# A change to a kernel

A Trainium2 kernel in raw Bass. Each change is traced through the code before it is run; then its result is given, and at the end why.

## The inputs

From the reference program:

~~~python
D_MODEL = 1024
BATCH = 1
SEQ = 128
DEPTH = 2
DEC_BATCH = 1
DEC_SEQ = 256
PAST_LEN = 128
GRID_W = 64
N_HEADS = 8
N_KV_HEADS = 2
HEAD_DIM = 64
ATTN_W = N_HEADS * HEAD_DIM
KV_W = N_KV_HEADS * HEAD_DIM
POOL_WINDOWS = (2, 4, 8, 16)
POOL_GROUPS = len(POOL_WINDOWS)
POOL_GROUP_W = 128
POOL_W = POOL_GROUPS * POOL_GROUP_W
A_IN_W = ATTN_W + 2 * KV_W + POOL_W
MIX_W = ATTN_W + POOL_W
CONV_W = D_MODEL
CONV_K = 3
PEER_HEADS = 8
PEER_NKEYS = 128
PEER_EXPERTS = PEER_NKEYS * PEER_NKEYS
PEER_TOPK = 16
PEER_DK = 128
PEER_BLOCK = 128
Q_BLOCK = 128
ROPE_THETA = 10000.0
N_ATTN_LAYERS = (DEPTH + 1) // 2
N_CONV_LAYERS = DEPTH // 2
EPS = 1e-6
kernel_name = "hybrid_diffusion_attn_pool_conv_peer_step"
_drawn_inputs = setup_inputs
def setup_inputs(seed: int = 0) -> dict:
    key = jax.random.key(seed)
    ks = jax.random.split(key, 24)
    def nrm(k, shape, s):
        return jax.random.normal(k, shape, jnp.float32) * s
    D = D_MODEL
    return {
        "x_prompt": nrm(ks[0], (BATCH, SEQ, D), 1.0),
        "x_sample": nrm(ks[1], (DEC_BATCH, DEC_SEQ, D), 1.0),
        "cache_k": nrm(ks[2], (DEC_BATCH, N_ATTN_LAYERS, PAST_LEN, N_KV_HEADS, HEAD_DIM), 1.0),
        "cache_v": nrm(ks[3], (DEC_BATCH, N_ATTN_LAYERS, PAST_LEN, N_KV_HEADS, HEAD_DIM), 1.0),
        "c": nrm(ks[4], (DEC_BATCH, D), 1.0),
        "c_ctx": nrm(ks[5], (D,), 1.0),
        "mod_w": nrm(ks[6], (DEPTH, D, 6 * D), 0.5 * D ** -0.5),
        "mod_b": nrm(ks[7], (DEPTH, 6 * D), 0.02),
        "norm1_g": 1.0 + nrm(ks[8], (DEPTH, D), 0.02),
        "norm2_g": 1.0 + nrm(ks[9], (DEPTH, D), 0.02),
        "a_in_w": nrm(ks[10], (N_ATTN_LAYERS, D, A_IN_W), D ** -0.5),
        "a_out_w": nrm(ks[11], (N_ATTN_LAYERS, MIX_W, D), MIX_W ** -0.5),
        "q_norm_g": 1.0 + nrm(ks[12], (N_ATTN_LAYERS, HEAD_DIM), 0.02),
        "k_norm_g": 1.0 + nrm(ks[13], (N_ATTN_LAYERS, HEAD_DIM), 0.02),
        "pool_w": nrm(ks[14], (N_ATTN_LAYERS, POOL_GROUPS, POOL_GROUP_W, POOL_GROUP_W), POOL_GROUP_W ** -0.5),
        "pool_scale": 0.5 + nrm(ks[15], (N_ATTN_LAYERS, POOL_W), 0.1),
        "c_in_w": nrm(ks[16], (N_CONV_LAYERS, D, 3 * CONV_W), D ** -0.5),
        "c_conv_w": nrm(ks[17], (N_CONV_LAYERS, CONV_K, CONV_W), CONV_K ** -0.5),
        "c_out_w": nrm(ks[18], (N_CONV_LAYERS, CONV_W, D), CONV_W ** -0.5),
        "peer_wq": nrm(ks[19], (DEPTH, D, PEER_HEADS * 2 * PEER_DK), D ** -0.5),
        "peer_subkeys": nrm(ks[20], (DEPTH, 2, PEER_NKEYS, PEER_DK), PEER_DK ** -0.5),
        "peer_u": nrm(ks[21], (DEPTH, PEER_EXPERTS, D), D ** -0.5),
        "peer_v": nrm(ks[22], (DEPTH, PEER_EXPERTS, D), 0.5),
        "final_g": 1.0 + nrm(ks[23], (D,), 0.02),
    }
def setup_inputs(seed=0):
    import zlib
    import numpy as np
    out = dict(_drawn_inputs(seed))
    spreads = {}
    factors = {'cache_k': 3.857,
     'cache_v': 3.38,
     'norm1_g': 2.959,
     'norm2_g': 3.024,
     'q_norm_g': 8.0,
     'k_norm_g': 2.819,
     'final_g': 2.918}
    for name, (base, spread) in spreads.items():
        noise = np.random.default_rng([zlib.crc32(name.encode()), seed]).standard_normal(out[name].shape)
        drawn = base * np.exp(spread * noise) if base else spread * noise
        out[name] = __import__('jax').numpy.asarray(drawn.astype(out[name].dtype))
    for name, factor in factors.items():
        out[name] = (out[name] * factor).astype(out[name].dtype)
    return out
~~~

## The kernel

This version passes the check below. Parts that the changes do not touch are left out, as marked.

~~~python
import concourse.bass as bass
from concourse import mybir
from contextlib import ExitStack, contextmanager
F32 = mybir.dt.float32
F32R = mybir.dt.float32r
BF16 = mybir.dt.bfloat16
U32 = mybir.dt.uint32
ALU = mybir.AluOpType
ACT = mybir.ActivationFunctionType
AX = mybir.AxisListType
P = 128
D = 1024
KC = D // P
NPROMPT, NSAMPLE = 128, 256
T = NPROMPT + NSAMPLE
# ... lines 16 to 23 left out
R_QG, R_KG, R_PS, R_CW = 0, 1, 2, 6
# ... lines 25 to 27 left out
STAGES = (("q", 4, 2), ("kvp", 6, 1), ("a_out", 8, 2), ("wq0", 16, 1), ("v0", 128, 1),
          ("c_in", 24, 1), ("c_out", 8, 1), ("wq1", 16, 1), ("v1", 128, 1))
UNIT0, FILLED0, PROJ0, DMAS = {}, {}, {}, {}
_u = _f = _p = 0
for _name, _n, _d in STAGES:
    UNIT0[_name], FILLED0[_name], PROJ0[_name], DMAS[_name] = _u, _f, _p, 16 * _d
# ... lines 34 to 37 left out
COUNT = {s[0]: s[1] for s in STAGES}
MODB = 256
SEGB = D // MODB
MODSEGS = 6
EARLY = 2
# ... lines 43 to 48 left out
class Steps:
# ... lines 50 to 60 left out
    def loop(self, turns, per):
        n0 = self.n
        with self.eng.Fori(0, turns) as i:
            self.extra = i * per
            yield i
            self.extra = 0
        assert self.n - n0 == per, (self.n - n0, per)
        self.n = n0 + turns * per
class Marks:
# ... lines 70 to 75 left out
    def wait(self, eng, name):
        eng.wait_ge(self.sem, self.names.index(name) + 1)
def build_step(nc, x_prompt, x_sample, cache_k, cache_v, c, c_ctx, mod_w, mod_b, norm1_g, norm2_g,
# ... lines 79 to 83 left out
    with ctx:
# ... lines 85 to 89 left out
        HH = sb("HH", [P, KC, T], F32R)
        HL = sb("HL", [P, KC, T], F32R)
        RAW = sb("RAW", [P, 2, D])
        WHI = [sb(f"WHI{i}", [P, D], F32R) for i in range(2)]
        WLO = [sb(f"WLO{i}", [P, D], F32R) for i in range(2)]
# ... lines 95 to 139 left out
        Z = ar(0, 10, T)
# ... lines 141 to 161 left out
        QT = ar(0, 16, T)
# ... lines 163 to 184 left out
        PS = ctx.enter_context(nc.psum_tensor("PS", [P, 8, 512], F32))
# ... lines 186 to 199 left out
        s_mrow = sem("s_mrow")
# ... lines 201 to 206 left out
        s_hhi, s_hlo = sem("s_hhi"), sem("s_hlo")
        raw_in = [sem(f"raw_in{i}") for i in range(2)]
        s_hi = sem("s_hi")
        s_lo = sem("s_lo")
        s_unit = sem("s_unit")
        s_ev = sem("s_ev")
# ... lines 213 to 241 left out
        s_yt, s_ytr, s_ye = sem("s_yt"), sem("s_ytr"), sem("s_ye")
        s_out = sem("s_out")
        s_free = sem("s_free")
# ... lines 245 to 264 stand in the diff
            return x.rearrange("p (m c) -> p c m", c=KC)
        block = ctx.enter_context(nc.Block())
        def s_tiles(eng, first, count, step):
            with eng.Fori(first // 2, (first + count) // 2) as i:
# ... lines 269 to 271 left out
        def filled(stage, pair):
            return FILLED0[stage] + DMAS[stage] * (pair + 1)
        @block.sync
        def _(sp):
# ... lines 276 to 278 left out
            cols = [(R_N1, norm1_g.rearrange("l (p k) -> p l k", k=KC)),
# ... lines 280 to 283 left out
            for at, src in cols:
                n = KC * src.shape[1]
                sp.dma_start(VT[:, at:at + n].rearrange("p (l k) -> p l k", k=KC), src).then_inc(s_vec, 16)
            rows = [(R_PS, pool_scale.rearrange("l (k p) -> (l k) p", p=P)),
                    (R_CW, c_conv_w.rearrange("l w (k p) -> (l w k) p", p=P))]
            for at, src in rows:
# ... lines 290 to 296 left out
            def load_mod(l, b, k):
                sp.dma_start(MODR[:, k, :, :], mod_w[l, :, bass.ds(b * MODB, MODB)]
                             .rearrange("(p k) m -> p k m", k=KC)).then_inc(mod_in[k], 16)
            for k in range(2):
                load_mod(0, k, k)
# ... lines 302 to 307 left out
            with sp.Fori(1, EARLY * SEGB // 2 + 1) as i:
                for k in range(2):
                    slot_free(s_mrow, 2 * i - 1 + k)
                    load_mod(0, 2 * i + k, k)
            def unit_free(n):
                slot_free(s_lo, n + 1)
            w_in = a_in_w[0, :, :]
            for u in range(COUNT["q"]):
                n = UNIT0["q"] + u
                unit_free(n)
                dst = RAW[:, n % 2, :].rearrange("p (k m) -> p k m", k=KC)
                for j in range(2):
                    h0 = 64 * (4 * j + u)
                    sp.dma_start(dst[:, :, 64 * j:64 * j + 64],
                                 w_in[:, h0:h0 + 64].rearrange("(p k) m -> p k m", k=KC)).then_inc(raw_in[n % 2], 16)
            def load_units(stage, w, m0, first=0):
                with sp.Fori(first // 2, COUNT[stage] // 2) as i:
                    for k in range(2):
                        unit_free(UNIT0[stage] + 2 * i + k)
# ... lines 327 to 335 left out
            sp.wait_ge(s_hlo, KC)
# ... lines 337 to 340 left out
            def load_a_out(u):
                unit_free(UNIT0["a_out"] + u)
                for j in range(2):
                    r = 64 * u + 256 * j if u < 4 else 128 * u + 64 * j
                    sp.dma_start(RAW[64 * j:64 * j + 64, u % 2, :], w_o[r:r + 64, :]).then_inc(raw_in[u % 2], 16)
            for u in range(2):
                load_a_out(u)
            for b in range(EARLY * SEGB + 2, MODSEGS * SEGB):
                sp.wait_ge(s_mrow, b - 1)
                load_mod(0, b, b % 2)
            for u in range(2, KC):
                load_a_out(u)
            def load_u(l, t, k):
                for a in range(4):
                    sp.dma_start(URAW[32 * a:32 * a + 32, k, :, :],
                                 peer_u[l, bass.ds(t * P, P), 256 * a:256 * a + 256].rearrange("(b e) m -> e b m", e=32))\
                        .then_inc(u_in[k], 16)
            def load_v(l, t, k):
                unit_free(UNIT0[f"v{l}"] + t)
# ... lines 360 to 374 left out
            for l in range(LAYERS):
                if l:
                    wc = c_in_w[0, :, :]
                    with sp.Fori(0, 4) as i:
                        for q in range(6):
                            unit_free(UNIT0["c_in"] + 6 * i + q)
# ... lines 381 to 384 left out
                    with sp.Fori(0, KC // 2) as i:
                        for k in range(2):
                            unit_free(UNIT0["c_out"] + 2 * i + k)
                            sp.dma_start(RAW[:, k, :], c_out_w[0, bass.ds((2 * i + k) * P, P), :]).then_inc(raw_in[k], 16)
                load_units(f"wq{l}", peer_wq[l, :, :], 0)
# ... lines 390 to 395 left out
                if l == 0:
                    for k in range(2):
                        sp.wait_ge(s_mrow, MODSEGS * SEGB - 1 + k)
                        load_mod(1, k, k)
# ... lines 400 to 403 left out
                for tile in range(TT):
# ... lines 405 to 408 left out
                    if l == 0:
                        pairs = MODSEGS * SEGB // 2
                        part = pairs // TT
                        with sp.Fori(tile * part + 1, min((tile + 1) * part + 1, pairs)) as i:
                            for k in range(2):
                                slot_free(s_mrow, 2 * pairs + 2 * i - 1 + k)
                                load_mod(1, 2 * i + k, k)
                for tile in range(TT):
# ... lines 417 to 419 left out
                    def store_step(i, k):
                        n = P // PIECES
                        first = (2 * i + k - at) * n
                        sp.dma_start(GD[l, bass.ds(first, n), :, tile * P:(tile + 1) * P].rearrange("i p t -> p i t"),
                                     STAGE[:, bass.ds(first, n), :]).then_inc(s_gst, 16)
# ... lines 425 to 439 left out
                with sp.Fori(1, P // 2) as i:
# ... lines 441 to 451 left out
        def _(pool):
            own = Steps(pool, s_pool)
            pool.memset(MEAN1[:, :], 1.0 / D).then_inc(s_cst, 16)
            pool.wait_ge(s_ev, 2 + 10)
            pool.wait_ge(s_att, 16 * 6)
            pool.wait_ge(s_hlo, KC)
            own.do(pool.memset(XPAD, 0.0))
            pads = ((8, 0, NPROMPT), (8 + NPROMPT + 16, NPROMPT, NSAMPLE))
            for g, win in enumerate(WINDOWS):
                zg = Z[:, 6 + g, :]
# ... lines 462 to 479 left out
            with pool.Fori(0, LAYERS * P // 2) as i:
# ... lines 481 to 484 left out
        def _(act):
            own = Steps(act, s_acts)
            nc.scalar.sem_inc(s_ev, 2)
# ... lines 488 to 493 left out
            def mod(l, first, last):
                with act.Fori(first, last) as i:
                    for q in range(SEGB):
                        act.wait_ge(s_mrow, SEGB * (MODSEGS * l + i) + q + 1)
                        nc.scalar.activation(MROW[:, q * MODB:(q + 1) * MODB], PS[0:2, 5 + q % 2, 0:MODB], ACT.Copy)\
                            .then_inc(s_mev, 1)
                    act.wait_ge(s_mtr, MODSEGS * l + i + 1)
                    nc.scalar.activation(MODT[:, l, bass.ds(KC * i, KC), :],
                                         PS[:, 7, 0:2 * KC].rearrange("p (a b) -> p a b", b=2), ACT.Copy).then_inc(s_mod, 1)
            def late_mod(b, bank):
                act.wait_ge(s_mrow, b + 1)
                q = b % SEGB
                nc.scalar.activation(MROW[:, q * MODB:(q + 1) * MODB], PS[0:2, bank, 0:MODB], ACT.Copy).then_inc(s_mev, 1)
                if q == SEGB - 1:
                    i = b // SEGB
                    act.wait_ge(s_mtr, i + 1)
                    nc.scalar.activation(MODT[:, 0, KC * i:KC * (i + 1), :],
                                         PS[:, bank + 1, 0:2 * KC].rearrange("p (a b) -> p a b", b=2), ACT.Copy).then_inc(s_mod, 1)
            mod(0, 0, EARLY)
            act.wait_ge(s_init, 2)
            nc.scalar.activation(SKT[:, :, :].rearrange("p a b -> p (a b)"), PS[:, 4, :], ACT.Copy).then_inc(s_act0, 1)
            def norm(n):
# ... lines 516 to 528 left out
                    return
                for k in range(KC):
                    act.wait_ge(s_t1, q0 := KC * n + k + 1)
                    for t0, m, cnd in SEGS:
# ... lines 533 to 538 stand in the diff
                if stage in ("a_out", "c_out"):
                    nc.scalar.activation(WHI[k][:, :].rearrange("p (c m) -> p c m", c=KC), chunk_view(RAW[:, k, :]), ACT.Copy)\
# ... lines 541 to 554 stand in the diff
                    evacuate(2 * i, 0)
                hi(NEXT[stage], 0, 0)
                if evacuate:
                    evacuate(2 * i + 1, 1)
            def to_view(view, stage, first):
                def evacuate(u, k):
                    act.wait_ge(s_unit, UNIT0[stage] + u + 3)
                    nc.scalar.activation(view[:, bass.ds(first + u, 1), :].rearrange("p a t -> p (a t)"),
# ... lines 563 to 570 stand in the diff
            mdve.wait(act, "var")
            mact.mark("root", nc.scalar.activation(ZS[:, :, :], VAR[:, :, :], ACT.Abs_reciprocal_sqrt))
            mpe.wait(act, "kv")
            mact.mark("kpast", nc.scalar.activation(KALL[:, NSAMPLE:T], PS[:, 7, 0:P], ACT.Copy))
            mact.mark("vtok", nc.scalar.activation(VTOK[:, :, :], PS[:, 7, P:512].rearrange("p (a b) -> p a b", a=3), ACT.Copy))
            for b in LATE0:
                late_mod(b, 0)
            mpe.wait(act, "ktok")
            mact.mark("ktok", nc.scalar.activation(KTOK, PS[:, 0, 0:P], ACT.Copy))
# ... lines 580 to 599 stand in the diff
                mpe.wait(act, f"pw{g}")
                mact.mark(f"ph{g}", nc.scalar.activation(HH[:, 4 + g, :], PS[:, g, 0:T], ACT.Copy,
                                                         scale=VT[:, R_PS + g:R_PS + g + 1]))
# ... lines 603 to 618 stand in the diff
                    if tile:
                        act.wait_ge(s_l1, g)
                    nc.scalar.activation(SC[:, :, :].rearrange("p (a b) c -> p a (b c)", a=4), PS[:, 3:7, :], ACT.Copy)\
                        .then_inc(s_scc, 1)
# ... lines 623 to 634 left out
                def gates(tile, turn, group):
                    act.wait_ge(s_gm, 4 + 32 * (TT * l + tile) + 4 * turn + group + 1)
                    nc.scalar.activation(STAGE[:, :, bass.ds(16 * turn + 4 * group, 4)].rearrange("p i t -> p t i"),
# ... lines 638 to 645 left out
                for tile in range(TT):
# ... lines 647 to 659 left out
                    cols = slice(tile * P, tile * P + P)
                    nc.scalar.activation(IT1[:, cols], PS[:, 7, 0:P], ACT.Copy)
                    nc.scalar.activation(IT2[:, cols], PS[:, 7, P:2 * P], ACT.Copy).then_inc(s_pte, 1)
                for tile in range(TT):
                    if tile:
                        act.wait_ge(s_gst, 16 * PIECES * (TT * l + tile))
                    with act.Fori(0, TURNS) as i:
# ... lines 667 to 677 left out
                def w_hi(i, k):
                    t = 2 * i + k
                    act.wait_ge(s_w, P * l + t + 1)
                    act.wait_ge(s_unit, UNIT0[f"v{l}"] + t + 1)
# ... lines 682 to 684 left out
                with act.Fori(0, P // 2 - 1) as i:
                    w_hi(i, 1)
                    hi(v, i, 1)
                    w_hi(i + 1, 0)
                    hi(v, i + 1, 0)
                w_hi(P // 2 - 1, 1)
                hi(v, P // 2 - 1, 1)
                if l == 0:
                    hi("c_in", 0, 0)
                act.wait_ge(s_unit, UNIT0[v] + P + 2)
# ... lines 695 to 703 left out
        def _(pe):
            nc.tensor.sem_inc(s_unit, 2)
# ... lines 706 to 721 left out
            def mod(l, first, last):
                with pe.Fori(first, last) as i:
                    row = MODSEGS * l + i
                    for q in range(SEGB):
                        pe.wait_ge(mod_in[q % 2], 8 * SEGB * row + 16 * (q // 2 + 1))
                        if q >= 2:
                            pe.wait_ge(s_mev, SEGB * row + q - 1)
# ... lines 729 to 731 left out
                        ins.then_inc(s_mrow, 1)
                    pe.wait_ge(s_mod, row + 1)
                    pe.wait_ge(s_mev, SEGB * (row + 1))
# ... lines 735 to 738 left out
            def late_mod(b, bank):
                q = b % SEGB
                pe.wait_ge(mod_in[b % 2], 16 * (b // 2 + 1))
                pe.wait_ge(s_mev, b)
                for kc in range(KC):
                    ins = nc.tensor.matmul(PS[0:2, bank, 0:MODB], COND[:, kc, :], MODR[:, b % 2, kc, :],
                                           start=kc == 0, stop=kc == KC - 1)
                ins.then_inc(s_mrow, 1)
                if q == SEGB - 1:
                    row = b // SEGB
                    pe.wait_ge(s_mod, row + 1)
                    pe.wait_ge(s_mev, b + 1)
                    for m in range(KC):
                        ins = nc.tensor.matmul(PS[:, bank + 1, 2 * m:2 * m + 2], chunk_view(MROW[:, :])[:, m, :], IDENT[0:2, 0:2],
                                               start=True, stop=True)
                    ins.then_inc(s_mtr, 1)
            def late_mod_left(b):
                pe.wait_ge(s_mev, b + 1)
                pe.wait_ge(s_mod, 1 + (b + 1) // SEGB)
            mod(0, 0, EARLY)
            def norm(n):
                for k in range(KC):
# ... lines 761 to 768 stand in the diff
                        pe.wait_ge(s_ev, PROJ0[stage] + u + 1)
                        for k in range(KC):
                            cols = slice(k * P, k * P + P)
                            nc.tensor.matmul(PS[:, s, 0:T], WHI[s][:, cols], HH[:, k, :], start=k == 0, stop=False)
                            nc.tensor.matmul(PS[:, s, 0:T], WHI[s][:, cols], HL[:, k, :], start=False, stop=False)
                            ins = nc.tensor.matmul(PS[:, s, 0:T], WLO[s][:, cols], HH[:, k, :], start=False, stop=k == KC - 1)
                        ins.then_inc(s_unit, 1)
            def project_out(stage):
                for u in range(KC):
                    pe.wait_ge(s_lo, UNIT0[stage] + u + 3)
                    for k in range(KC):
                        cols = slice(k * P, k * P + P)
                        nc.tensor.matmul(PS[:, k, 0:T], WHI[u % 2][:, cols], HH[:, u, :], start=u == 0, stop=False)
                        nc.tensor.matmul(PS[:, k, 0:T], WHI[u % 2][:, cols], HL[:, u, :], start=False, stop=False)
# ... lines 783 to 793 stand in the diff
            pe.wait_ge(s_att, 16 * 6)
            nc.tensor.transpose(PS[:, 7, 0:P], KPAST, IDENT[:, :])
            for tile in range(TT):
                ins = nc.tensor.transpose(PS[:, 7, (tile + 1) * P:(tile + 2) * P], Z[:, 5, tile * P:tile * P + P], IDENT[:, :])
            mpe.mark("kv", ins)
            for b in LATE0:
                late_mod(b, 0)
            late_mod_left(LATE1 - 1)
            mdve.wait(pe, "qn")
            mpe.mark("ktok", nc.tensor.transpose(PS[:, 0, 0:P], QN[:, 4, 0:P], IDENT[:, :]))
            for q in range(5):
                ins = nc.tensor.matmul(PS[:, 2 + q, 0:NSAMPLE], ROT[:, :], QN[:, q, NPROMPT:T], start=True, stop=True)
            mpe.mark("rot", ins)
            def scores(b):
                qt, j = BATCHES[b]
                rows = slice(64 * j, 64 * j + 64)
                if b:
                    mact.wait(pe, f"e{b - 1}")
                else:
                    mact.wait(pe, "ktok")
                if b == 2:
                    mdve.wait(pe, "rope")
                    mact.wait(pe, "kpast")
                for q in range(4):
                    if qt == 0:
                        ins = nc.tensor.matmul(PS[:, q, 0:P], QN[rows, q, 0:P], QN[rows, 4, 0:P], start=True, stop=True)
                    else:
                        ins = nc.tensor.matmul(PS[:, q, 0:T], RQ[rows, q, (qt - 1) * P:qt * P], KALL[rows, :], start=True, stop=True)
# ... lines 822 to 838 stand in the diff
                        ins = nc.tensor.transpose(PS[:, 4 + q, kt * P:kt * P + P], PROB[b % 2][:, q, kt * P:kt * P + P], IDENT[:, :])
                mpe.mark(f"t{b}", ins)
                mact.wait(pe, f"pt{b}")
                for kt in range(nkt):
                    if qt == 0:
                        val = VTOK[:, 0, rows]
                    else:
# ... lines 846 to 851 stand in the diff
            for g in range(4):
                pe.wait_ge(s_pm, g + 1)
                mpe.mark(f"pw{g}", nc.tensor.matmul(PS[:, g, 0:T], PW[:, g, :], Z[:, 6 + g, :], start=True, stop=True))
            mdve.wait(pe, "pl3")
            late_mod_left(MODSEGS * SEGB - 1)
            project_out("a_out")
# ... lines 858 to 870 stand in the diff
                    else:
                        pe.wait_ge(s_ev, 2 + PROJ0[f"wq{l}"] + 16)
                    for u in range(16):
                        ins = nc.tensor.matmul(PS[:, 3 + u // 4, (u % 4) * P:(u % 4) * P + P],
                                               QT[:, u, tile * P:tile * P + P], SKT[:, 2 * l + u % 2, :], start=True, stop=True)
                    ins.then_inc(s_sc, 1)
                def turn_picks(tile):
                    g = TT * l + tile
                    pe.wait_ge(s_pick, g + 1)
                    if l == 0:
                        pe.wait_ge(s_mod, 1 + MODSEGS + (tile + 1) * MODSEGS // TT)
# ... lines 882 to 884 left out
                    for q, src in enumerate((ID1, ID2, GT.rearrange("p a b -> p (a b)"))):
                        ins = nc.tensor.transpose(PS[:, 7, q * P:q * P + P], src, IDENT[:, :])
                    ins.then_inc(s_ptr, 1)
                def s_tile(i, k):
# ... lines 889 to 891 left out
                    for c_ in range(KC):
                        cols = slice(c_ * P, c_ * P + P)
                        nc.tensor.matmul(PS[:, k, 0:T], UHI[k][:, cols], HH[:, c_, :], start=c_ == 0, stop=False)
                        nc.tensor.matmul(PS[:, k, 0:T], UHI[k][:, cols], HL[:, c_, :], start=False, stop=False)
                        ins = nc.tensor.matmul(PS[:, k, 0:T], ULO[k][:, cols], HH[:, c_, :], start=False, stop=c_ == KC - 1)
                    ins.then_inc(s_S, 1)
                def gates(tile, turn, k):
                    b = 2 * TURNS * (TT * l + tile) + 2 * turn + k
# ... lines 900 to 908 left out
                def v_tile(i, k, first=False, last=False):
                    t = 2 * i + k
                    pe.wait_ge(s_wlo, P * l + t + 1)
                    pe.wait_ge(s_lo, UNIT0[f"v{l}"] + t + 3)
                    for tile in range(TT):
                        tok = slice(tile * P, tile * P + P)
                        for q, (e, w) in enumerate(((EHI, WHI), (EHI, WLO), (ELO, WHI))):
                            for half in range(2):
                                ins = nc.tensor.matmul(PS[:, 2 + 2 * tile + half, :], e[k][:, tok],
                                                       w[k][:, 512 * half:512 * half + 512],
                                                       start=first and q == 0, stop=last and q == 2)
                    ins.then_inc(s_unit, 1)
# ... lines 921 to 937 left out
                for tile in range(TT):
                    with pe.Fori(0, TURNS) as i:
# ... lines 940 to 948 left out
                v_tile(0, 0, first=True)
                v_tile(0, 1)
                with pe.Fori(1, P // 2 - 1) as i:
# ... lines 952 to 954 left out
                v_tile(P // 2 - 1, 1, last=True)
# ... lines 956 to 974 left out
        def _(dve):
            V = nc.vector
            own = Steps(dve, s_dve)
            V.sem_inc(s_lo, 2)
# ... lines 979 to 985 left out
            def modulation(l, first, last):
                cols = slice(KC * first, KC * last)
                dve.wait_ge(s_mod, 1 + MODSEGS * l + last)
                dve.wait_ge(s_vt, 1)
                own.do(V.tensor_tensor(MODT[:, l, cols, :], MODT[:, l, cols, :],
                                       MBT[:, 48 * l + cols.start:48 * l + cols.stop].unsqueeze(2)
                                       .to_broadcast([P, KC * (last - first), 2]), ALU.add))
                for which, r in ((0, R_N1), (1, R_N2)):
                    scale = 3 * which + 1
                    if first <= scale < last:
# ... lines 996 to 1003 left out
            def norm(n):
# ... lines 1005 to 1020 left out
                def low(k):
                    dve.wait_ge(s_hhi, (KC * n + k + 1) + (4 if n == 3 else 0))
                    for t0, m, cnd in SEGS:
                        ins = V.scalar_tensor_tensor(out=HL[:, k, t0:t0 + m], in0=T1[:, k % 2, t0:t0 + m],
                                                     scalar=MODT[:, l, 24 * which + k, cnd:cnd + 1],
                                                     in1=HH[:, k, t0:t0 + m].bitcast(F32), op0=ALU.add, op1=ALU.subtract)
                    ins.then_inc(s_hlo, 1)
                hlo0 = KC * n + (4 if n == 3 else 0)
                scaled(0)
                for k in range(KC):
                    if k + 1 < KC:
                        if k >= 1:
                            dve.wait_ge(s_hlo, hlo0 + k)
# ... lines 1034 to 1037 left out
            def lo(stage, pair, k):
                dve.wait_ge(s_hi, UNIT0[stage] + 2 * pair + k + 1)
                if stage in ("a_out", "c_out"):
                    wlo, whi = (w[:, :].rearrange("p (c m) -> p c m", c=KC) for w in (WLO[k], WHI[k]))
# ... lines 1042 to 1055 stand in the diff
                    evacuate(2 * i, 0)
                lo(NEXT[stage], 0, 0)
                if evacuate:
                    evacuate(2 * i + 1, 1)
# ... lines 1060 to 1065 left out
                ins.then_inc(sem_, 1)
            def to_residual(stage, l):
                dve.wait_ge(s_unit, UNIT0[stage] + KC + 2)
                for k in range(KC):
# ... lines 1070 to 1077 stand in the diff
            mact.wait(dve, "root")
            rsqrt_step(ZS[:, :, :], VAR[:, :, :], QN[:, :, :])
            V.scalar_tensor_tensor(out=QN[:, 0:4, :], in0=Z[:, 0:4, :], scalar=VT[:, R_QG:R_QG + 1],
                                   in1=ZS[:, 0:4, :], op0=ALU.mult, op1=ALU.mult)
            mdve.mark("qn", V.scalar_tensor_tensor(out=QN[:, 4, :], in0=Z[:, 4, :], scalar=VT[:, R_KG:R_KG + 1],
                                                   in1=ZS[:, 4, :], op0=ALU.mult, op1=ALU.mult))
            mdve.wait(dve, "qn")
            mpe.wait(dve, "rot")
# ... lines 1086 to 1088 left out
            own.mark(V.tensor_tensor(VAR[:, :, 0:NSAMPLE], PS[:, 2:7, 0:NSAMPLE],
                                     SIN.unsqueeze(1).to_broadcast([P, 5, NSAMPLE]), ALU.mult))
            own.wait()
# ... lines 1092 to 1100 stand in the diff
                mact.wait(dve, f"e{b}")
# ... lines 1102 to 1107 stand in the diff
                                                    HH[rows, 0:4, qt * P:qt * P + P].bitcast(F32), ALU.subtract))
            for g in range(4):
                mact.wait(dve, f"ph{g}")
                mdve.mark(f"pl{g}", V.scalar_tensor_tensor(out=HL[:, 4 + g, :], in0=PS[:, g, 0:T],
                                                           scalar=VT[:, R_PS + g:R_PS + g + 1],
                                                           in1=HH[:, 4 + g, :].bitcast(F32), op0=ALU.mult, op1=ALU.subtract))
            modulation(0, EARLY, MODSEGS)
            los("a_out")
            to_residual("a_out", 0)
# ... lines 1117 to 1122 stand in the diff
                        u = 6 * i + 3 * jj + what
                        j = 2 * i + jj
                        dve.wait_ge(s_unit, UNIT0["c_in"] + u + 3)
                        own.wait()
                        if what == 0:
                            own.mark(V.tensor_copy(GC, PS[:, k, 0:T]))
                            own.wait()
                            V.sem_inc(s_ev, 1)
                        elif what == 1:
                            own.mark(V.tensor_tensor(UP[:, 1:1 + NPROMPT], PS[:, k, 0:NPROMPT], GC[:, 0:NPROMPT], ALU.mult))
                            V.tensor_tensor(UP[:, 2 + NPROMPT:2 + T], PS[:, k, NPROMPT:T], GC[:, NPROMPT:T], ALU.mult).then_inc(s_ev, 1)
                            own.wait()
                            dve.wait_ge(s_ev, 2 + PROJ0["c_in"] + u + 1)
                            tap = [VT[:, bass.ds(R_CW + 8 * w + j, 1)] for w in range(3)]
                            own.do(V.tensor_scalar(YA[:, 0:T + 1], UP[:, 0:T + 1], tap[0], None, ALU.mult))
                            for w in (1, 2):
                                own.do(V.scalar_tensor_tensor(out=YA[:, 0:T + 1], in0=UP[:, w:w + T + 1], scalar=tap[w],
                                                              in1=YA[:, 0:T + 1], op0=ALU.mult, op1=ALU.add))
                        else:
# ... lines 1142 to 1150 stand in the diff
                                lo("c_in", 3 * i + 3, 0)
# ... lines 1152 to 1159 stand in the diff
                    V.sem_inc(s_cm, KC)
                    for k in range(0, KC, 2):
                        dve.wait_ge(s_hhi, 3 * KC + k // 2 + 1)
                        V.tensor_tensor(HL[:, k:k + 2, :], CM[:, k:k + 2, :], HH[:, k:k + 2, :].bitcast(F32), ALU.subtract)\
# ... lines 1164 to 1171 stand in the diff
                    V.transpose(UT[:, k, :].rearrange("p (c b e) -> p c b e", c=KC, b=4),
                                URAW[:, k, :, :].rearrange("p b (j c) -> p c b j", c=KC)).then_inc(s_tr, 1)
                def s_step(i, k):
# ... lines 1175 to 1179 left out
                def top16(vals, idx, src, rest, rows, beside):
                    def turn(step, u):
                        if (step, u) in beside:
                            next_u()
                    for u in range(rows):
                        turn(0, u)
                        ins = V.max(vals[:, u, 0:8], src[:, u, :])
                    own.do(ins)
                    for u in range(rows):
                        turn(1, u)
# ... lines 1190 to 1192 left out
                    for u in range(rows):
                        turn(2, u)
                        ins = V.max(vals[:, u, 8:16], rest[:, u, :])
                    own.do(ins)
                    for u in range(rows):
                        turn(3, u)
                        ins = V.max_index(idx[:, u, 8:16], vals[:, u, 8:16], rest[:, u, :])
                    return ins
                def pick_tail(tile):
                    cols = slice(tile * P, tile * P + P)
                    dve.wait_ge(s_pte, TT * l + tile + 1)
                    bank = PS[:, 7, 2 * P:3 * P]
                    own.do(V.tensor_copy(GP[:, 0, cols], bank))
                    own.do(V.tensor_tensor(GRES, bank, GP[:, 0, cols], ALU.subtract))
                    own.do(V.tensor_copy(GP[:, 1, cols], GRES))
                    V.tensor_tensor(GP[:, 2, cols], GRES, GP[:, 1, cols], ALU.subtract).then_inc(s_pts, 1)
# ... lines 1209 to 1256 left out
                def one_hots(tile, turn, k, at):
                    dve.wait_ge(s_gm, 2 * (2 * TURNS * (TT * l + tile) + 2 * turn + k) + 2)
                    tok = bass.ds(tile * P + 16 * turn + BATCH * k, BATCH)
# ... lines 1260 to 1267 left out
                    dve.wait_ge(s_oh, 2 * TURNS * (TT * l + tile) + 2 * turn + k + 1)
                at = TT * (S_LEVEL1 + S_LEVEL2)
                for tile in range(TT):
                    with own.loop(TURNS, 2) as i:
# ... lines 1272 to 1289 left out
                with dve.Fori(0, P // 2 - 1) as i:
                    w_lo(i, 1)
                    lo(v, i, 1)
                    weigh(i + 1, 0)
                    w_lo(i + 1, 0)
                    lo(v, i + 1, 0)
                    weigh(i + 1, 1)
                w_lo(P // 2 - 1, 1)
                lo(v, P // 2 - 1, 1)
                if l == 0:
                    lo("c_in", 0, 0)
# ... lines 1301 to 1308 left out
def _tables():
# ... lines 1310 to 1313 left out
    rot = np.zeros((128, 128), f)
    for m in range(128):
        if m % 32 < 16:
            rot[m + 16, m] = -1
        else:
            rot[m - 16, m] = 1
# ... lines 1320 to 1325 left out
    for g, win in enumerate((2, 4, 8, 16)):
# ... lines 1327 to 1332 left out
    return {"k_ident": ident, "k_headmean": headmean, "k_rot": rot, "k_cos": np.cos(ang).astype(f),
            "k_sin": np.sin(ang).astype(f), "k_rcnt": rcnt, "k_iota": iota}
def kernel(**inputs):
# ... lines 1336 to 1345 left out
    for i, (name, shape) in enumerate(zip(("y_prompt", "y_sample", "new_k", "new_v"), _OUTS)):
# ... lines 1347 to 1350 left out
~~~

## The check

Each version is built for the chip and then run in the instruction-level simulator with its race detector on. The run must end, and the outputs must be finite and agree with the reference within bounds. A version can fail by a data race, a semaphore race, a deadlock, NaN or inf, wrong values, a read of memory that it has not written, or a refusal by the build. The simulator fills memory that was never written with NaN and refuses most reads of bytes that still belong to an earlier tile. The race detector takes semaphore waits and drains, with what follows from them, as order. Queue order serves between TensorE's matmuls and transposes, except in the row-tile case below; on another engine it does not order a compute instruction's write after an earlier compute instruction's read, whatever the distance. It also counts as data races, when nothing orders them, two engines on one PSUM bank and 32-partition quadrant, reads included; two matmuls from different row tiles of one tiling mode into one bank and quadrant; and two Pool instructions in which different Q7 cores both read or both write the same 16 partitions, the cores being counted from each operand's start partition. A wait on an engine's compute instruction covers its earlier compute instructions. Most reads of SBUF or PSUM bytes last written under another tensor's name are refused, padding included.

## Change 1, to the kernel above

~~~diff
--- before.py
+++ after.py
@@ -245,20 +245,22 @@
         s_mpe, s_mact, s_mdve = sem("s_mpe"), sem("s_mact"), sem("s_mdve")
         BATCHES = [(qt, j) for qt in range(TT) for j in range(2)]
         NBT = len(BATCHES)
-        LATE1 = 16
-        LATE0 = range(EARLY * SEGB, LATE1)
+        BESIDE = (1, 4, 6, 7)
+        LATE00 = EARLY * SEGB
+        LATE1 = 17
+        LATE0 = range(LATE00 + len(BESIDE), LATE1)
         LATE2 = range(LATE1 + NBT, MODSEGS * SEGB)
-        pe_names = ["hm", "kv", "ktok", "rot", "s0"]
+        pe_names = ["hm", "kv", "ktok", "rot", "s0", "s1"]
         for b in range(NBT):
-            pe_names += ([f"s{b + 1}"] if b + 1 < NBT else []) + [f"t{b}", f"o{b}"]
+            pe_names += [f"t{b}", f"o{b}"] + ([f"s{b + 2}"] if b + 2 < NBT else [])
         pe_names += [f"pw{g}" for g in range(4)]
-        act_names = ["zsq", "root", "kpast", "vtok", "ktok"]
+        act_names = ["zsq", "root", "kpast", "vtok", "ktok", "e0"]
         for b in range(NBT):
-            act_names += [f"e{b}", f"pt{b}", f"oh{b}"]
+            act_names += ([f"e{b + 1}"] if b + 1 < NBT else []) + [f"pt{b}", f"oh{b}"]
         act_names += [f"ph{g}" for g in range(4)]
-        dve_names = ["var", "qn", "rope"]
+        dve_names = ["var", "qn", "rope", "nb0", "p0"]
         for b in range(NBT):
-            dve_names += [f"nb{b}", f"p{b}", f"ol{b}"]
+            dve_names += ([f"nb{b + 1}", f"p{b + 1}"] if b + 1 < NBT else []) + [f"ol{b}"]
         dve_names += [f"pl{g}" for g in range(4)]
         mpe, mact, mdve = Marks(s_mpe, pe_names), Marks(s_mact, act_names), Marks(s_mdve, dve_names)
         def chunk_view(x):
@@ -533,6 +535,8 @@
                         ins = nc.scalar.activation(HH[:, k, t0:t0 + m], T1[:, k % 2, t0:t0 + m], ACT.Identity,
                                                    bias=MODT[:, l, 24 * which + k, cnd:cnd + 1])
                     ins.then_inc(s_hhi, 1)
+                    if n == 0 and k in BESIDE:
+                        late_mod(LATE00 + BESIDE.index(k), 5)
             def hi(stage, pair, k):
                 act.wait_ge(raw_in[k], filled(stage, pair))
                 act.wait_ge(s_unit, UNIT0[stage] + 2 * pair + k + 1)
@@ -541,14 +545,20 @@
                         .then_inc(s_hi, 1)
                 else:
                     nc.scalar.activation(WHI[k][:, :], RAW[:, k, :], ACT.Copy).then_inc(s_hi, 1)
-            def his(stage, evacuate=None):
-                with act.Fori(0, COUNT[stage] // 2 - 1) as i:
-                    hi(stage, i, 1)
+            def his(stage, evacuate=None, fresh=False):
+                def turn(i, second=True):
+                    if second:
+                        hi(stage, i, 1)
                     if evacuate:
                         evacuate(2 * i, 0)
                     hi(stage, i + 1, 0)
                     if evacuate:
                         evacuate(2 * i + 1, 1)
+                if fresh:
+                    turn(0, second=False)
+                if COUNT[stage] // 2 - 1 > fresh:
+                    with act.Fori(int(fresh), COUNT[stage] // 2 - 1) as i:
+                        turn(i)
                 i = COUNT[stage] // 2 - 1
                 hi(stage, i, 1)
                 if evacuate:
@@ -563,8 +573,9 @@
                                          PS[:, k, 0:T], ACT.Copy).then_inc(s_ev, 1)
                 return evacuate
             hi("q", 0, 0)
+            hi("q", 0, 1)
             norm(0)
-            his("q", to_view(Z, "q", 0))
+            his("q", to_view(Z, "q", 0), fresh=True)
             his("kvp", to_view(Z, "kvp", 4))
             act.wait_ge(s_ev, 2 + 10)
             mact.mark("zsq", nc.scalar.activation(ZS[:, :, :], Z[:, 0:5, :], ACT.Square))
@@ -580,20 +591,25 @@
             mact.wait(act, "ktok")
             act.dma_start(new_k[0, 0, :, :, :].rearrange("s h d -> s (h d)"), KTOK).then_inc(s_nkv, 16)
             act.dma_start(new_v[0, 0, :, :, :].rearrange("s h d -> s (h d)"), VTOK[:, 0, :]).then_inc(s_nkv, 16)
-            for b, (qt, j) in enumerate(BATCHES):
-                n = P if qt == 0 else T
+            def exponents(b):
+                n = P if BATCHES[b][0] == 0 else T
                 mdve.wait(act, f"nb{b}")
                 for q in range(4):
                     ins = nc.scalar.activation(PROB[b % 2][:, q, 0:n], PS[:, q, 0:n], ACT.Exp, bias=NB[:, q:q + 1],
                                                scale=0.125, accum_out=SM[:, q:q + 1])
                 mact.mark(f"e{b}", ins)
-                late_mod(LATE1 + b, 5)
+            exponents(0)
+            for b, (qt, j) in enumerate(BATCHES):
+                n = P if qt == 0 else T
+                if b + 1 < NBT:
+                    exponents(b + 1)
                 mpe.wait(act, f"t{b}")
                 mact.mark(f"pt{b}", nc.scalar.activation(PROBT[:, :, 0:n], PS[:, 4:8, 0:n], ACT.Copy))
                 mpe.wait(act, f"o{b}")
                 rows = slice(64 * j, 64 * j + 64)
                 mact.mark(f"oh{b}", nc.scalar.activation(HH[rows, 0:4, qt * P:qt * P + P],
                                                          PS[rows, 4, :].rearrange("p (a b) -> p a b", a=4), ACT.Copy))
+                late_mod(LATE1 + b, 5)
             for b in LATE2:
                 late_mod(b, 5)
             for g in range(4):
@@ -603,16 +619,18 @@
             his("a_out")
             for l in range(LAYERS):
                 if l:
+                    hi("c_in", 0, 1)
                     norm(2)
-                    his("c_in")
+                    his("c_in", fresh=True)
                     for k in range(0, KC, 2):
                         act.wait_ge(s_cm, KC)
                         nc.scalar.activation(HH[:, k:k + 2, :], CM[:, k:k + 2, :], ACT.Copy).then_inc(s_hhi, 1)
                     his("c_out")
                 else:
                     act.wait_ge(s_nkv, 32)
+                hi(f"wq{l}", 0, 1)
                 norm(2 * l + 1)
-                his(f"wq{l}", to_view(QT, f"wq{l}", 0))
+                his(f"wq{l}", to_view(QT, f"wq{l}", 0), fresh=True)
                 def copy_scores(tile):
                     g = TT * l + tile
                     act.wait_ge(s_sc, g + 1)
@@ -761,8 +779,20 @@
                     pe.wait_ge(s_sq, KC * n + k + 1)
                     nc.tensor.matmul(PS[:, NORM_BANK[n], 0:T], MEAN1[:, :], SQ[:, k % 2, :], start=k == 0, stop=k == KC - 1)\
                         .then_inc(s_ss, 1)
-            def project(stage):
-                with pe.Fori(0, COUNT[stage] // 2) as i:
+            def project(stage, chunks=None):
+                if chunks is not None:
+                    pe.wait_ge(s_lo, UNIT0[stage] + 4)
+                    pe.wait_ge(s_ev, PROJ0[stage] + 2)
+                    for k in range(KC):
+                        pe.wait_ge(s_hlo, chunks + k + 1)
+                        cols = slice(k * P, k * P + P)
+                        for s in range(2):
+                            nc.tensor.matmul(PS[:, s, 0:T], WHI[s][:, cols], HH[:, k, :], start=k == 0, stop=False)
+                            nc.tensor.matmul(PS[:, s, 0:T], WHI[s][:, cols], HL[:, k, :], start=False, stop=False)
+                            ins = nc.tensor.matmul(PS[:, s, 0:T], WLO[s][:, cols], HH[:, k, :], start=False, stop=k == KC - 1)
+                            if k == KC - 1:
+                                ins.then_inc(s_unit, 1)
+                with pe.Fori(0 if chunks is None else 1, COUNT[stage] // 2) as i:
                     for s in range(2):
                         u = 2 * i + s
                         pe.wait_ge(s_lo, UNIT0[stage] + u + 3)
@@ -783,11 +813,12 @@
                         ins = nc.tensor.matmul(PS[:, k, 0:T], WLO[u % 2][:, cols], HH[:, u, :], start=False, stop=u == KC - 1)
                     ins.then_inc(s_unit, 1)
             norm(0)
-            pe.wait_ge(s_hhi, KC)
-            pe.wait_ge(s_hlo, KC)
-            project("q")
+            for b in range(LATE00, LATE0[0]):
+                late_mod(b, 5)
+            project("q", 0)
             project("kvp")
             mact.wait(pe, "zsq")
+            late_mod_left(LATE0[0] - 1)
             for q in range(5):
                 ins = nc.tensor.matmul(PS[:, 2 + q, 0:T], HMEAN[:, :], ZS[:, q, :], start=True, stop=True)
             mpe.mark("hm", ins)
@@ -822,17 +853,15 @@
                 mpe.mark(f"s{b}", ins)
             mdve.wait(pe, "rope")
             scores(0)
+            scores(1)
             for b, (qt, j) in enumerate(BATCHES):
                 rows = slice(64 * j, 64 * j + 64)
                 nkt = 1 if qt == 0 else 3
-                if b + 1 < NBT:
-                    scores(b + 1)
                 if b:
                     mdve.wait(pe, f"ol{b - 1}")
+                    late_mod_left(LATE1 + b - 1)
                 else:
                     mact.wait(pe, "vtok")
-                late_mod(LATE1 + b, 5)
-                late_mod_left(LATE1 + b)
                 mdve.wait(pe, f"p{b}")
                 for q in range(4):
                     for kt in range(nkt):
@@ -846,6 +875,9 @@
                         val = VTOK[:, 1 + kt, rows] if kt < 2 else VPAST[:, rows]
                     ins = nc.tensor.matmul(PS[rows, 4, :], val, PROBT[:, :, kt * P:kt * P + P], start=kt == 0, stop=kt == nkt - 1)
                 mpe.mark(f"o{b}", ins)
+                if b + 2 < NBT:
+                    scores(b + 2)
+                late_mod(LATE1 + b, 5)
             for b in LATE2:
                 late_mod(b, 5)
             mact.wait(pe, f"e{NBT - 1}")
@@ -858,13 +890,11 @@
             for l in range(LAYERS):
                 if l:
                     norm(2)
-                    pe.wait_ge(s_hlo, 3 * KC)
-                    project("c_in")
+                    project("c_in", 2 * KC)
                     pe.wait_ge(s_hlo, 3 * KC + 4)
                     project_out("c_out")
                 norm(2 * l + 1)
-                pe.wait_ge(s_hlo, (4 * KC + 4) if l else 2 * KC)
-                project(f"wq{l}")
+                project(f"wq{l}", 3 * KC + 4 if l else KC)
                 def tile_scores(tile):
                     if tile:
                         pe.wait_ge(s_scc, TT * l + tile)
@@ -1042,14 +1072,20 @@
                     V.tensor_tensor(wlo, chunk_view(RAW[:, k, :]), whi.bitcast(F32), ALU.subtract).then_inc(s_lo, 1)
                 else:
                     V.tensor_tensor(WLO[k][:, :], RAW[:, k, :], WHI[k][:, :].bitcast(F32), ALU.subtract).then_inc(s_lo, 1)
-            def los(stage, evacuate=None):
-                with dve.Fori(0, COUNT[stage] // 2 - 1) as i:
-                    lo(stage, i, 1)
+            def los(stage, evacuate=None, fresh=False):
+                def turn(i, second=True):
+                    if second:
+                        lo(stage, i, 1)
                     if evacuate:
                         evacuate(2 * i, 0)
                     lo(stage, i + 1, 0)
                     if evacuate:
                         evacuate(2 * i + 1, 1)
+                if fresh:
+                    turn(0, second=False)
+                if COUNT[stage] // 2 - 1 > fresh:
+                    with dve.Fori(int(fresh), COUNT[stage] // 2 - 1) as i:
+                        turn(i)
                 i = COUNT[stage] // 2 - 1
                 lo(stage, i, 1)
                 if evacuate:
@@ -1070,8 +1106,9 @@
                     add_gated(k, k, l, 16, s_res)
             modulation(0, 0, EARLY)
             lo("q", 0, 0)
+            lo("q", 0, 1)
             norm(0)
-            los("q")
+            los("q", fresh=True)
             los("kvp")
             mpe.wait(dve, "hm")
             mdve.mark("var", V.tensor_scalar(VAR[:, :, :], PS[:, 2:7, 0:T], EPS, None, ALU.add))
@@ -1092,9 +1129,8 @@
             own.mark(V.tensor_tensor(RQ[:, :, :], RQ[:, :, :], VAR[:, 0:4, 0:NSAMPLE], ALU.add))
             mdve.mark("rope", V.tensor_tensor(KALL[:, 0:NSAMPLE], KALL[:, 0:NSAMPLE], VAR[:, 4, 0:NSAMPLE], ALU.add))
             mdve.wait(dve, "rope")
-            for b, (qt, j) in enumerate(BATCHES):
-                n = P if qt == 0 else T
-                rows = slice(64 * j, 64 * j + 64)
+            def softmax(b):
+                n = P if BATCHES[b][0] == 0 else T
                 mpe.wait(dve, f"s{b}")
                 own.do(V.tensor_reduce(MX, PS[:, 0:4, 0:n], AX.X, ALU.max))
                 mdve.mark(f"nb{b}", V.tensor_scalar(NB, MX, -0.125, None, ALU.mult))
@@ -1102,6 +1138,11 @@
                 own.do(V.reciprocal(RV, SM))
                 mdve.mark(f"p{b}", V.tensor_tensor(PROB[b % 2][:, :, 0:n], PROB[b % 2][:, :, 0:n],
                                                    RV.unsqueeze(2).to_broadcast([P, 4, n]), ALU.mult))
+            softmax(0)
+            for b, (qt, j) in enumerate(BATCHES):
+                if b + 1 < NBT:
+                    softmax(b + 1)
+                rows = slice(64 * j, 64 * j + 64)
                 mact.wait(dve, f"oh{b}")
                 mdve.mark(f"ol{b}", V.tensor_tensor(HL[rows, 0:4, qt * P:qt * P + P],
                                                     PS[rows, 4, :].rearrange("p (a b) -> p a b", a=4),
@@ -1117,6 +1158,7 @@
             for l in range(LAYERS):
                 if l:
                     modulation(1, 0, MODSEGS)
+                    lo("c_in", 0, 1)
                     norm(2)
                     own.mark(V.memset(UP, 0.0))
                     def evac(i, jj, what, k):
@@ -1142,9 +1184,11 @@
                             cm = CM[:, bass.ds(j, 1), :].rearrange("p a t -> p (a t)")
                             own.mark(V.tensor_tensor(cm[:, 0:NPROMPT], PS[:, k, 0:NPROMPT], YA[:, 0:NPROMPT], ALU.mult))
                             V.tensor_tensor(cm[:, NPROMPT:T], PS[:, k, NPROMPT:T], YA[:, NPROMPT + 1:T + 1], ALU.mult).then_inc(s_ev, 1)
-                    def conv_pair(i, last=False):
+                    def conv_pair(i, first=False, last=False):
                         for q in range(6):
-                            if q < 5:
+                            if first and q == 0:
+                                pass
+                            elif q < 5:
                                 k = (q + 1) % 2
                                 lo("c_in", 3 * i + (q + 1) // 2, k)
                             elif not last:
@@ -1152,8 +1196,9 @@
                             else:
                                 lo("c_out", 0, 0)
                             evac(i, q // 3, q % 3, q % 2)
-                    with own.loop(3, 12) as i:
-                        conv_pair(i)
+                    conv_pair(0, first=True)
+                    with own.loop(2, 12) as i:
+                        conv_pair(i + 1)
                     conv_pair(3, last=True)
                     dve.wait_ge(s_ev, 2 + PROJ0["c_in"] + 24)
                     own.wait()
@@ -1164,8 +1209,9 @@
                             .then_inc(s_hlo, 1)
                     los("c_out")
                     to_residual("c_out", 1)
+                lo(f"wq{l}", 0, 1)
                 norm(2 * l + 1)
-                los(f"wq{l}")
+                los(f"wq{l}", fresh=True)
                 def turn_u(i, k):
                     dve.wait_ge(u_in[k], 64 * (P // 2 * l + i + 1))
                     dve.wait_ge(s_ulo, P * l + 2 * i + k + 1)
~~~

### Trace

**Step 1. The hunks in order.**
- Names: `BESIDE = (1, 4, 6, 7)`, `LATE00 = 8`, `LATE1 = 17`. `LATE0` becomes range(12, 17) and `LATE2` range(23, 24). The mark lists of PE, ACT and DVE are reordered so that batch b+1 starts earlier.
- ACT `norm`: after `s_hhi` of chunk k in `BESIDE`, n == 0, `late_mod(8 + index, 5)` on banks 5 and 6, with `s_mrow`, `s_mev`, `s_mtr`, `s_mod`.
- ACT `his`: a `fresh` form with turn 0 outside the loop. `hi("q", 0, 1)` now comes before `norm(0)`, with `WHI[1]`, `raw_in[1]`, `s_hi`.
- ACT attention: `exponents(b + 1)` before `pt{b}`, and `late_mod(LATE1 + b, 5)` after `oh{b}`.
- ACT layers: early `hi` of unit 1 for c_in and wq.
- PE `project(stage, chunks)`: units 0 and 1 interleaved per chunk on banks 0 and 1, waiting on `s_hlo`.
- PE start: after `norm(0)`, `late_mod(8..11, 5)`, then `project("q", 0)`.
- PE attention: `scores(b + 2)` and `late_mod(LATE1 + b, 5)` after `o{b}`. Layers: base counts 16, 28 and 8 for `s_hlo`.
- DVE: the `fresh` form of `los`, early `lo` of unit 1, `softmax(b + 1)` ahead, and `conv_pair(0, first=True)` plus `own.loop(2, 12)`.
- The sync engine has no hunk.

**Step 2. Mark order.** PE marks s0, s1, then t0, o0, s2, t1, o1, s3, up to t5, o5, and the list is `t{b}, o{b}, s{b+2}`. ACT marks e0, then e1, pt0, oh0, and ends pt5, oh5. DVE marks nb0, p0, nb1, p1, ol0, and ends ol5. All three lists match the issue order, so a wait by index means the right instruction.

**Step 3. The early unit 1.** Does `hi("q", 0, 1)` block? It waits `raw_in[1]` for unit 1 and `s_unit >= 0 + 0 + 1 + 1 = 2`, which `nc.tensor.sem_inc(s_unit, 2)` gives. DVE's `lo("q", 0, 1)` waits `s_hi >= 2`, which follows. After both, `s_lo` is 2 + 2 = 4, exactly what `project` asks with `UNIT0[stage] + 4`. For `COUNT["q"] = 4`, `turn(0, second=False)` runs, 1 > True is false, so no loop is built, and the tail does `hi(q, 1, 1)`. Units 0, 1, 2, 3 each appear once.

**Step 4. Which modulation blocks are loaded by then?** PE now runs b = 8, 9, 10, 11 before `project("q", 0)`. Its wait is `pe.wait_ge(mod_in[b % 2], 16 * (b // 2 + 1))`: for b = 8, `mod_in[0] >= 80`; for 9, `mod_in[1] >= 80`; for 10, `mod_in[0] >= 96`; for 11, `mod_in[1] >= 96`.

The sync side: `for k in range(2): load_mod(0, k, k)` brings blocks 0 and 1. Then `sp.Fori(1, EARLY * SEGB // 2 + 1)` is i = 1..4, with `load_mod(0, 2 * i + k, k)`, so blocks 2..9. Five loads per slot, 80 on each semaphore. Blocks 8 and 9 are therefore served: block 8 waits `s_mrow` of 7 and block 9 of 8, both reached in `mod(0, 0, EARLY)`.

Block 10 is the first of `for b in range(EARLY * SEGB + 2, MODSEGS * SEGB)`, and this loop stands after `sp.wait_ge(s_hlo, KC)` and after `load_a_out(0)` and `load_a_out(1)`. The suspicion is whether these can pass while PE and ACT wait for block 10.

**Step 5. The wait on `s_hlo`.** ACT at k = 6 of `norm(0)`: it increments `s_hhi` to 7 and calls `late_mod(LATE00 + BESIDE.index(6), 5)`, which is b = 10, and so `act.wait_ge(s_mrow, 11)`. `s_mrow` reaches 10 with blocks 0..9, and the eleventh increment is PE's matmul of block 10. PE stands at `mod_in[0] >= 96`. ACT never reaches k = 7, so `s_hhi` stays at 7. DVE's `low(7)` waits `s_hhi >= 8`, so `s_hlo` stays at 7. SP waits `s_hlo >= 8` before it can reach the load of block 10. The ring is SP on DVE, DVE on ACT, ACT on PE, PE on SP's DMA.

**Step 6. A second closure, independent of that wait.** `load_a_out(0)` does `unit_free(10)`, a wait `s_lo >= 11`, which is the `lo` of unit 8. That needs `hi` of unit 8, which needs `s_unit >= 9`: seven units projected. PE's `project("q", 0)` comes behind `late_mod(10, 5)`. So even with `s_hlo` met, SP could not pass.

Could another queue load block 10? `load_mod` is defined in the sync block. The body of `slot_free` and a few sync lines are left out. If an unseen line loaded block 10 as well, the printed loop starting at 10 would load it twice and the counts `16 * (b // 2 + 1)` would break for the passing code. In the passing code b = 10 ran after kvp, behind `mpe.mark("kv", ins)`, so the same sync order was harmless there.

**Step 7. Does anything fail earlier?** Block 8 at k = 1 and block 9 at k = 4 use banks 5 and 6. ACT's read of bank 5 follows `s_mrow`, and PE's next write waits `s_mev >= b`. Block 8 has q = 0, so no transpose. PE's wait `s_mev >= 8` is met by ACT's `mod`. PE finishes all of `norm(0)`'s matmuls before b = 8, and its sums come from `s_sq`, ahead of ACT's chunk loop in `norm`; the squares' lines are left out, but they feed statistics that the `s_t1` scaling needs, so this gives no earlier stop on the printed lines. `NORM_BANK` is left out, so an overlap of bank 5 cannot be judged.

**Step 8. Remaining places, briefly.** In attention, `t{b}` writes banks 4 to 7 after `late_mod_left(LATE1 + b - 1)`, which waits for ACT's copy out of bank 5. `late_mod(LATE1 + b, 5)` follows `mact.wait(pe, f"pt{b}")`, so the transposes have been read. `scores(b + 2)` waits `e{b+1}` before overwriting banks 0 to 3. `PROB[b % 2]` for batch b + 2 is written after `pt{b+1}` in ACT order, by which time `t{b}` is done. In layer 1, `3 * KC + 4 + KC = 36` equals the former `4 * KC + 4`. `conv_pair` covers i = 0, 1, 2, 3 once. These places show no fault before the ring above.

**Step 9. Weighing.** The ring in step 5 does not depend on timing: every schedule brings PE to block 10 with `mod_in[0]` at 80, and SP cannot issue that load until `s_hlo` reaches 8, which needs ACT past k = 6. Blocks 8 and 9 fit, blocks 10 and 11 do not. The forecast is that the run stops in the first norm with PE, ACT, DVE and SP waiting on each other.

Verdict before the run: it deadlocks (chance of passing: 3 in 100).

### Result

The version deadlocked.

~~~text
DeadlockException: Deadlock detected!
simulate(): machine quiescent with 16 timeline(s) still parked — deadlock:
  core 0 I-126: parked on SemWait { wait: SyncWait { sync_type: semaphore, id: 125, ant_name: Some("s_lo"), wait_mode: sem_ge_reg, wait_value: None, wait_reg: Some("SP_tmp_123") }, receive_overhead_ns: 0 }
  core 0 I-2599: parked on SemWait { wait: SyncWait { sync_type: semaphore, id: 127, ant_name: Some("s_ev"), wait_mode: sem_ge_imm, wait_value: Some(12), wait_reg: None }, receive_overhead_ns: 8 }
  core 0 I-2775: parked on SemWait { wait: SyncWait { sync_type: semaphore, id: 111, ant_name: Some("s_mrow"), wait_mode: sem_ge_imm, wait_value: Some(11), wait_reg: None }, receive_overhead_ns: 8 }
  core 0 I-5041: parked on SemWait { wait: SyncWait { sync_type: semaphore, id: 109, ant_name: Some("mod_in0"), wait_mode: sem_ge_imm, wait_value: Some(96), wait_reg: None }, receive_overhead_ns: 12 }
  core 0 I-9357: parked on SemWait { wait: SyncWait { sync_type: semaphore, id: 120, ant_name: Some("s_hhi"), wait_mode: sem_ge_imm, wait_value: Some(8), wait_reg: None }, receive_overhead_ns: 7 }
[cut]
~~~

## Trying a fix

Steps 4 to 6 found it: `mod_in0` >= 96 and `s_mrow` >= 11 are block 10, `s_hhi` >= 8 is chunk 7. SP's register wait on `s_lo` is likely earlier, at kvp. Blocks 10 and 11 must load after q's units, which ACT needs first.

~~~diff
--- before.py
+++ after.py
@@ -323,4 +323,7 @@
                     sp.dma_start(dst[:, :, 64 * j:64 * j + 64],
                                  w_in[:, h0:h0 + 64].rearrange("(p k) m -> p k m", k=KC)).then_inc(raw_in[n % 2], 16)
+            for b in range(EARLY * SEGB + 2, LATE0[0]):
+                sp.wait_ge(s_mrow, b - 1)
+                load_mod(0, b, b % 2)
             def load_units(stage, w, m0, first=0):
                 with sp.Fori(first // 2, COUNT[stage] // 2) as i:
@@ -348,5 +351,5 @@
             for u in range(2):
                 load_a_out(u)
-            for b in range(EARLY * SEGB + 2, MODSEGS * SEGB):
+            for b in range(LATE0[0], MODSEGS * SEGB):
                 sp.wait_ge(s_mrow, b - 1)
                 load_mod(0, b, b % 2)
~~~

The new waits are `s_mrow` >= 9 and 10, met by blocks 8 and 9, which need only q's first units and loaded blocks. Slots are overwritten after their matmuls, and each block is loaded once, 12 to 23 in the old place. The risk is that kvp's loads now stand behind block 9, and that the deadlock hid a race, for instance on the left-out `NORM_BANK`. A pass is likelier than not. Chance of passing: 82 in 100.

The patched version passed the check.

The pass confirms that loading blocks 10 and 11 earlier ends the ring; no chip ran the patched version. It cures the fault and keeps the whole change, but whatever SP loads next, likely kvp, now also waits for `s_mrow` 10.

"after q's units" is too strong: ACT needs units 0 and 1 first, so by the printed lines a place between units 1 and 2 would do too. "need only q's first units" leaves out PE's `norm(0)`, ahead of block 8, and ACT's copy of block 8 at chunk 1, for which block 9 waits. The place at kvp is a guess at left-out lines.

## Why change 1 failed

The deciding rule, from the code: a queue issues in order, so a load that a wait needs must not stand behind a wait needing its result.

In the passing kernel the same sync order was safe, because block 10 was used only after kvp.

The ring lies in program order and semaphores, so a chip would hang too (not run).

The trace in hindsight. The forecast was right. Steps 4 and 5 decided it: 80 against 96, and the ring.

Step 1, "The mark lists of PE, ACT and DVE are reordered": PE's list is only written differently and keeps its order, s0, s1, t0, o0, s2 and so on; only those of ACT and DVE change.

Step 5 stops SP too late with "SP waits `s_hlo >= 8`": the message parks it on `s_lo`, likely kvp's unit 4 at 5. The ring is otherwise the same.

Step 7, "use banks 5 and 6": blocks 8 and 9 touch bank 5 alone; bank 6 comes with block 11, where q is 3.

Step 8, "is written after `pt{b+1}` in ACT order": `exponents(b + 2)` comes before `pt{b+1}`, and after `pt{b}` and `oh{b}`; `pt{b}` waits for `t{b}`, so its closure holds.

The failing run settles step 6's doubt about another loader of block 10, and shows that blocks 8 and 9 were served. The patched version's pass shows no fault on bank 5, which step 7 could not judge.

To carry over. When a consumer is moved earlier, find its load on the issuing queue and list every wait in front of it there; none may need work that comes after the moved consumer.
